# A change to a kernel

A Trainium2 kernel in raw Bass. Each change is traced through the code before it is run; then its result is given, and at the end why.

## The inputs

From the reference program:

~~~python
D_MODEL = 2048
BATCH = 1
SEQ = 256
DEPTH = 2
HEAD_DIM = 128
N_SLOTS = D_MODEL // HEAD_DIM
N_EVEN = (DEPTH + 1) // 2
N_ODD = DEPTH // 2
NSA_HEADS = 8
NSA_GROUPS = 2
NSA_HPG = NSA_HEADS // NSA_GROUPS
CMP_BLOCK = 32
CMP_STRIDE = 16
CMP_HIDDEN = 256
SEL_BLOCK = 64
SEL_TOP_N = 16
WINDOW = 512
MLA_HEADS = 8
MLA_Q_RANK = 512
MLA_KV_RANK = 256
MLA_NOPE = 128
MLA_ROPE = 64
MLA_V = 128
DSA_HEADS = 16
DSA_KV_HEADS = 4
IDX_HEADS = 16
IDX_DIM = 64
IDX_ROPE = 32
DSA_TOPK_MAX = 256
REL_BUCKETS = 32
REL_MAX_DIST = 128
FFN_HIDDEN = 4096
CONV_WIDTH = 3
ROPE_THETA = 10000.0
EPS = 1e-6
Q_BLOCK = 128
NEG = -1e30
FORCE = 1e9
EVEN_COLS = NSA_HEADS * HEAD_DIM + 6 * NSA_GROUPS * HEAD_DIM + 3 * NSA_HEADS + MLA_Q_RANK + MLA_KV_RANK + MLA_ROPE
EVEN_OUT = NSA_HEADS * HEAD_DIM + MLA_HEADS * MLA_V
ODD_COLS = DSA_HEADS * HEAD_DIM + 2 * DSA_KV_HEADS * HEAD_DIM + IDX_HEADS * IDX_DIM + IDX_DIM + IDX_HEADS
ODD_OUT = DSA_HEADS * HEAD_DIM
~~~

The reference program's inputs, by name, type and shape:

~~~text
x: float32 [1, 256, 2048]
c: float32 [1, 2048]
rel_bias: float32 [32, 16]
ada_w: float32 [2, 2, 2048, 6144]
ada_b: float32 [2, 2, 6144]
norm_g: float32 [2, 2, 2048]
ev_w_in: float32 [1, 2048, 3416]
ev_w_out: float32 [1, 2048, 2048]
nsa_qk_g: float32 [1, 2, 128]
cmp_pe: float32 [1, 2, 32, 128]
cmp_w1: float32 [1, 2, 4096, 256]
cmp_b1: float32 [1, 2, 256]
cmp_w2: float32 [1, 2, 256, 128]
cmp_b2: float32 [1, 2, 128]
mla_q_norm_g: float32 [1, 512]
mla_kv_norm_g: float32 [1, 256]
mla_w_uq: float32 [1, 512, 1536]
mla_w_ukv: float32 [1, 256, 2048]
mla_nope_g: float32 [1, 2, 128]
mla_rope_g: float32 [1, 2, 64]
od_w_in: float32 [1, 2048, 4176]
od_w_out: float32 [1, 2048, 2048]
dsa_qk_g: float32 [1, 2, 128]
ffn_w_up: float32 [2, 2048, 8192]
ffn_conv_w: float32 [2, 3, 8192]
ffn_conv_b: float32 [2, 8192]
ffn_w_down: float32 [2, 4096, 2048]
~~~

## The kernel

This version passes the check below. Parts that the changes do not touch are left out, as marked.

~~~python
import math
from contextlib import ExitStack, contextmanager
import numpy as np
import concourse.bass as bass
from concourse import mybir
F32 = mybir.dt.float32
F32R = mybir.dt.float32r
ALU = mybir.AluOpType
ACT = mybir.ActivationFunctionType
AX_X = mybir.AxisListType.X
P = 128
D = 2048
S = 256
ST = S // P
KT = D // P
# ... lines 16 to 22 left out
NCMP = S // CMP_STRIDE - 1
# ... lines 24 to 26 left out
EPS, NEG = 1e-6, -1e30
TAKEN = -3e38
E_Q, E_KV, E_GATE = 0, NSA_H * HD, NSA_H * HD + 6 * NSA_G * HD
E_CQ = E_GATE + 3 * NSA_H
E_CKV, E_KPE = E_CQ + Q_RANK, E_CQ + Q_RANK + KV_RANK
# ... lines 32 to 37 left out
O_COLS = O_IW + IDX_H
NB = 512
UK = 2
RING = 4
UNIT = UK * NB
ROWS = {}
# ... lines 44 to 99 left out
        self.handle, self.n = handle, 0
class Lane:
# ... lines 102 to 107 left out
    def after(self):
        if self.last is not None:
            self.eng.wait_ge(self.last[0].handle, self.last[1])
    @contextmanager
    def loop(self, start, end, per, tail):
        base = {s: s.n for s in per}
        assert base[tail] > 0
        self.after()
        with self.eng.Fori(start, end) as i:
            for s, k in per.items():
                s.n = base[s] + (i - start) * k
            self.last = (tail, tail.n)
            yield i
        for s, k in per.items():
            s.n = base[s] + k * (end - start)
        self.last = (tail, tail.n)
NATIVE = ("cmp", "uq", "ukv")
AHEAD = 3
def weight_plan():
    at, native, plan, skipped = 0, 0, {}, {}
# ... lines 128 to 133 left out
def trunk_program(nc, x, c, rel_bias, ada_w, ada_b, norm_g, ev_w_in, ev_w_out, nsa_qk_g, cmp_pe, cmp_w1, cmp_b1,
# ... lines 135 to 140 left out
    PAIRS_BEFORE = {(0, "in"): 0, (0, "out"): 8, (1, "in"): 16, (1, "out"): 24,
                    (2, "in"): 40, (2, "out"): 48, (3, "in"): 56, (3, "out"): 64}
    ctx = ExitStack()
    with ctx:
        def sb(name, shape, dt=F32):
            return ctx.enter_context(nc.sbuf_tensor(name, shape, dt))
        def sem(name):
            return ctx.enter_context(nc.semaphore(name))
        def sig(name):
            return Signal(sem(name))
        x_sb = sb("x_sb", [P, ST, D])
        with nc.sbuf_tensor("hT", [P, KT, S], F32) as hT:
# ... lines 153 to 155 left out
        acc = sb("acc", [P, 3, D])
        aring = sb("aring", [P, 2, D])
        ring_hi = sb("ring_hi", [P, RING, UNIT], F32R)
        with nc.sbuf_tensor("ring", [P, RING, UNIT], F32) as ring:
            pass
        ring_lo = sb("ring_lo", [P, RING, UNIT], F32R)
        con = sb("con", [P, C_COLS])
        prm = sb("prm", [P, PRM])
# ... lines 164 to 173 stand in the diff
        sm = sb("sm", [P, 3, 2])
        rw = sb("rw", [P, 3, 2])
        cbias = sb("cbias", [P, ST, NCMP, NSA_H])
        gs = sb("gs", [P, 3])
        NORMED = ST * O_COLS
        SPLIT = NORMED + ST * D
        def layout(*tensors):
            with ExitStack() as region:
                return [region.enter_context(nc.sbuf_tensor(*t)) for t in tensors]
        wide, side, kT, kpT, qT, knT, qpT, L, PT = layout(
            ("wide", [P, NORMED], F32),
            ("side", [P, 7168], F32),
            ("kT", [P, 4, S], F32), ("kpT", [ROPE, S], F32), ("qT", [P, 2, S], F32), ("knT", [P, 2, S], F32),
# ... lines 187 to 192 stand in the diff
                                   ("act_hi", [P, FT, S], F32R))
        _, cbuf, sgate, rtmp = layout(("below_cbuf", [P, SPLIT + KT * S], F32),
# ... lines 195 to 204 left out
        xn = side[:, 0:ST * D].rearrange("p (t n) -> p t n", t=ST)
# ... lines 206 to 236 left out
            return 4 * (u // 2) + 3 + u % 2
        params_in = sem("params_in")
# ... lines 239 to 245 stand in the diff
        pe_s, act_s, dve_s, pool_s = sig("pe_s"), sig("act_s"), sig("dve_s"), sig("pool_s")
        ada_used = sig("ada_used")
        acc_clear = sig("acc_clear")
        cols_done = sig("cols_done")
        hi_ok, lo_ok = sig("hi_ok"), sig("lo_ok")
# ... lines 251 to 253 left out
        cs_ok, ones_ok = sig("cs_ok"), sig("ones_ok")
        modc_ok = sig("modc_ok")
        xsq, xsd, xn_ok = sig("xsq"), sig("xsd"), sig("xn_ok")
# ... lines 257 to 260 left out
        res_out = sig("res_out")
        up_conv, up_silu, up_pair = sig("up_conv"), sig("up_silu"), sig("up_pair")
        cw_ok, gconv = sig("cw_ok"), sig("gconv")
# ... lines 264 to 276 left out
        def _(sp):
            def row_load(r, at, src):
                n = src.shape[0]
                sp.dma_start(rows[at:at + n, r, :], src).then_inc(rows_in, 16)
# ... lines 281 to 294 left out
            for dst, src in ((con[:, :], k_con), (hot, k_hot), (negrow, k_neg), (tbl, rel_bias),
# ... lines 296 to 298 left out
                sp.dma_start(dst, src).then_inc(params_in, 16)
            sp.dma_start(x_sb[:, :, :], x.rearrange("o (t p) n -> p (o t) n", p=P)).then_inc(x_in, 16)
            def unit(idx, u, src, dst):
                if not (isinstance(idx, int) and idx < RING):
                    sp.wait_ge(unit_used.handle, idx - (RING - 1))
                sp.dma_start(dst, src).then_inc(landed[u % RING], 16)
            def matrix(first, w, units, c0, n, idx_extra=0):
                for u in range(units):
                    g = first + u
                    src = wsrc(w, u * UK, UK, c0, n).rearrange("(k p) n -> p k n", p=P)
# ... lines 309 to 344 left out
            for b in range(4):
                sp.wait_ge(res_out.handle, 3 * 4 + b + 1)
# ... lines 347 to 396 stand in the diff
        EV_UNITS += [("mla", h) for h in range(MLA_H)]
        OD_UNITS = [("dsa", h) for h in range(DSA_H)]
# ... lines 399 to 418 left out
        EVA, ODA = Att("ev", EV_UNITS), Att("od", OD_UNITS)
        LAG = 2
        S_B, T_B, O_B, Q_B = 0, 2, 4, 6
# ... lines 422 to 430 left out
        def pe_attention(pe, lane, att):
            units, qh = att.units, att.qh
            def queries(n):
# ... lines 434 to 438 left out
                if q >= (1 if kind == "mla" else 2):
                    pe.wait_ge(att.q_ok.handle, q if kind == "mla" else q - 1)
# ... lines 441 to 450 left out
            def logits(n):
                q, b = qh[n], S_B + n % 2
                kind, h = units[n]
                pe.wait_ge(att.q_ok.handle, q + 1)
                if n >= 2:
                    pe.wait_ge(att.l_ok.handle, n - 1)
# ... lines 457 to 474 left out
            def output(n):
                kind, h = units[n]
                b = T_B + n % 2
                pe.wait_ge(att.w_ok.handle, n + 1)
                if n >= 2:
                    pe.wait_ge(att.pt_ok.handle, n - 1)
# ... lines 481 to 489 left out
            def values(n):
# ... lines 491 to 493 left out
                if first and q >= 2:
                    pe.wait_ge(att.o_out.handle, q - 1)
                pe.wait_ge(att.pt_ok.handle, n + 1)
# ... lines 497 to 500 left out
                else:
# ... lines 502 to 505 left out
                    late = ps[:, O_B + q % 2, P:S]
# ... lines 507 to 524 left out
        def _(pe):
            lane = Lane(pe)
            def wait_unit(u, extra=0):
                pe.wait_ge(landed[u % RING], extra * 4 + 16 * (u // RING + 1))
# ... lines 529 to 546 left out
                ins = nc.tensor.matmul(ps[:, b, :], con[:, C_FLIP:C_FLIP + P], wide[:, b * 512:(b + 1) * 512], start=True, stop=True)
            lane.done(ins, flipped)
# ... lines 549 to 563 stand in the diff
                        pe.wait_ge((hT_act if b % 2 == 0 else hT_dve).handle, 8 * n + 2 * ((b - 4) // 2 + 1))
                    for k in range(2):
                        for t in range(ST):
                            ins = nc.tensor.transpose(ps[:, 4 + b % 4, k * S + t * P:k * S + (t + 1) * P],
                                                      xn[:, t, (2 * b + k) * P:(2 * b + k + 1) * P], ident)
                    lane.done(ins, xT)
            h_parts = ((lambda k: hT_hi[:, k, :]), (lambda k: hT_lo[:, k, :]))
            act_parts = ((lambda k: act_hi[:, k, :]), (lambda k: act_lo[:, k, :]))
            def rows_block(name, first, units, n, bank, left, extra=0, pairs_before=None):
                for u in range(units):
# ... lines 574 to 576 left out
                    else:
                        pe.wait_ge(lo_ok.handle, extra + nth(name, first + u))
# ... lines 579 to 594 left out
            def in_proj(name, n, pairs, cols, seen):
# ... lines 596 to 598 left out
                with pe.Fori(1, pairs) as i:
                    for b in range(2):
                        pe.wait_ge(proj_out.handle, i * 2 + (seen + b - 1))
                        rows_block(name, 8 * b, 8, NB, 2 * b, h_parts, i * 16)
                unit_used.n = base + (pairs - 1) * 16
# ... lines 604 to 610 stand in the diff
            def out_side(name, n, units, left):
                rows_block(name, 0, units, NB, 0, left, pairs_before=PAIRS_BEFORE[n, "out"])
                if n % 2 == 1:
                    pe.wait_ge(up_pair.handle, 32 * (n // 2 + 1))
                gate_rows(n)
                rows_block(name, units, units, NB, 2, left)
                for b in range(2):
                    pe.wait_ge(res_out.handle, 4 * n + 1 + b)
                    rows_block(name, units * (2 + b), units, NB, 2 * b, left)
            def up(name, f):
                def one_pass(i):
                    for s in range(2):
                        if f > 0 or not isinstance(i, int):
                            pe.wait_ge(up_pair.handle, i * 8 + (32 * f + 4 * s - 4))
                        for gv in range(2):
                            for u in range(8):
                                at = 16 * s + 8 * gv + u
                                g = PLAN[name] + at
                                pe.wait_ge(lo_ok.handle, i * 32 + nth(name, at))
                                if isinstance(i, int) and at < 8:
                                    pe.wait_ge(h_lo.handle, PAIRS_BEFORE[2 * f + 1, "in"] + u + 1)
                                w_hi, w_lo = (r[:, g % RING, :].rearrange("p (k n) -> p k n", k=UK) for r in (ring_hi, ring_lo))
                                for k in range(UK):
                                    for q in range(4):
                                        o = ps[:, 4 * s + 2 * gv + q // 2, (q % 2) * S:(q % 2 + 1) * S]
                                        hi, lo = (w[:, k, q * P:(q + 1) * P] for w in (w_hi, w_lo))
                                        start, stop = u == 0 and k == 0 and q % 2 == 0, u == 7 and k == UK - 1
                                        kt = u * UK + k
                                        nc.tensor.matmul(o, hi, hT_hi[:, kt, :], start=start, stop=False, skip_group_check=True)
                                        nc.tensor.matmul(o, hi, hT_lo[:, kt, :], start=False, stop=False, skip_group_check=True)
                                        ins = nc.tensor.matmul(o, lo, hT_hi[:, kt, :], start=False, stop=stop,
                                                               skip_group_check=True)
                                lane.done(ins, unit_used)
# ... lines 644 to 646 left out
            def even_mixer():
# ... lines 648 to 659 left out
                for b in range(3):
# ... lines 661 to 664 left out
                    for k in range(2):
                        col = (E_CQ + (2 * b + k) * P) if b < 2 else E_CKV + k * P
# ... lines 667 to 709 left out
                pe.wait_ge(EVA.o_out.handle, NSA_H + MLA_H)
            def odd_mixer():
# ... lines 712 to 742 left out
                pe_attention(pe, lane, ODA)
                pe.wait_ge(ODA.o_out.handle, DSA_H)
# ... lines 745 to 752 stand in the diff
                    out_side("ev_out", n, 8, h_parts)
                elif n == 2:
# ... lines 755 to 757 left out
                else:
                    up(f"up{n // 2}", n // 2)
                    pe.wait_ge(up_pair.handle, 32 * (n // 2) + 28)
                    out_side(f"down{n // 2}", n, 16, act_parts)
        @block.scalar
        def _(act):
            lane = Lane(act)
            def run(sig_, out_, in_, f, chain=False, **kw):
                if chain:
                    lane.after()
# ... lines 768 to 777 stand in the diff
            act.wait_ge(flipped.handle, 1)
            for b in range(8):
                run(bias_ok, bias[:, 2 * b:2 * b + 2, :], ps[:, b, :].rearrange("p (h s) -> p h s", h=2), ACT.Copy)
            def high(name, u, extra=0, w=UNIT):
                g = PLAN[name] + u
                act.wait_ge(landed[g % RING], extra * 4 + 16 * (g // RING + 1))
                run(hi_ok, ring_hi[:, g % RING, 0:w], ring[:, g % RING, 0:w], ACT.Copy)
            def highs(name, u0, u1, extra=0, w=UNIT):
# ... lines 786 to 799 stand in the diff
                        act.wait_ge(xT.handle, 8 * n + b + 1)
                        for k in range(2):
                            kt = 2 * b + k
                            run(hT_act, hT[:, kt, :], ps[:, 4 + b % 4, k * S:(k + 1) * S], ACT.Identity,
                                bias=modc[:, 0, kt:kt + 1], scale=modc[:, 1, kt:kt + 1])
                        act.wait_ge(hT_act.handle, hT_act.n)
                    else:
                        act.wait_ge(hT_dve.handle, 8 * n + b + 1)
                    run(h_hi, hT_hi[:, 2 * b:2 * b + 2, :], hT[:, 2 * b:2 * b + 2, :], ACT.Copy)
# ... lines 809 to 828 left out
            def out_side(name, n, units, next_name):
                for u in range(units):
                    if n % 2 == 1:
                        act.wait_ge(up_pair.handle, 32 * (n // 2) + turns_for(u))
# ... lines 833 to 837 left out
                    else:
                        run(h_hi, hT_hi[:, 2 * u:2 * u + 2, :], hT[:, 2 * u:2 * u + 2, :], ACT.Copy)
                        if u >= AHEAD:
                            high(name, u)
                highs(name, units, units + AHEAD)
# ... lines 843 to 849 stand in the diff
                run(sig_, scr[:, 0:width], src, ACT.Square, chain=True, scale=width ** -0.5, accum_out=st[:, col:col + 1])
            def attention(att):
                units, qh = att.units, att.qh
                def queries(n):
                    if n >= len(units) or n not in att.first_of:
                        return
                    q = qh[n]
                    kind, h = units[n]
                    act.wait_ge(att.q_raw.handle, q + 1)
                    if q >= 2:
                        act.wait_ge(att.s_ok.handle, att.last_of[q - 2] + 1)
                    bank = Q_B if kind == "mla" else Q_B + q % 2
                    if kind == "mla":
                        run(None, qpT[:, q % 2, :], ps[0:ROPE, Q_B + 1, 0:S], ACT.Copy, scale=(HD + ROPE) ** -0.5)
                        run(None, knT[:, q % 2, :], ps[:, Q_B, S:2 * S], ACT.Copy, scale=prm[:, ROWS["nope_g"][0] + 1:ROWS["nope_g"][0] + 2])
                    g = {"dsa": 1, "mla": 2}.get(kind, 0)
                    run(att.q_ok, qT[:, q % 2, :], ps[:, bank, 0:S], ACT.Copy, scale=gs[:, g:g + 1])
                def exps(n):
                    kind, h = units[n]
                    act.wait_ge(att.l_ok.handle, n + 1)
                    for t, off, nk in ((1, 0, S), (0, S, P)):
                        if kind == "cmp":
                            off, nk = t * NCMP, NCMP
                        run(att.p_ok if t == 0 else None, L[:, n % 3, off:off + nk], L[:, n % 3, off:off + nk], ACT.Exp,
                            bias=nmx[:, n % 3, t:t + 1], accum_out=sm[:, n % 3, t:t + 1])
                def probs(n):
                    kind, h = units[n]
                    act.wait_ge(att.t_ok.handle, n + 1)
                    if n >= 2:
                        act.wait_ge(att.o_ok.handle, n - 1)
                    if kind == "cmp":
                        run(att.pt_ok, PT[0:NCMP, n % 2, 0:S], ps[0:NCMP, T_B + n % 2, 0:S], ACT.Copy)
                    else:
                        run(att.pt_ok, PT[:, n % 2, :], ps[:, T_B + n % 2, 0:3 * P], ACT.Copy)
                queries(0)
                for n in range(len(units) + LAG):
                    queries(n + 1)
                    if n < len(units):
                        exps(n)
                    if n >= LAG:
                        probs(n - LAG)
            def even_mixer():
# ... lines 892 to 904 left out
                for b in range(2):
                    run(ek_ok, kT[:, 2 * b:2 * b + 2, :], ps[:, 4 + b, :].rearrange("p (k s) -> p k s", k=2), ACT.Copy,
                        scale=prm[:, ROWS["nsa_g"][0] + 1:ROWS["nsa_g"][0] + 2])
                for b in range(3):
                    act.wait_ge(ek_T.handle, 3 + b)
                    for k in range(2):
                        col = ROWS["qn_g"][0] + 2 * b + k
# ... lines 912 to 914 left out
                for a in range(2):
                    act.wait_ge(unit_used.handle, PLAN["cmp"] + 8 * (a + 1))
                    for hc in range(2):
                        col = ROWS["b1"][0] + 2 * a + hc
                        run(hid_ok, hid[:, a, hc, :], ps[:, 2 * a + hc, 0:NSA_G * NCMP], ACT.Gelu_apprx_tanh, bias=prm[:, col:col + 1])
                act.wait_ge(kc_T.handle, 1)
                for g in range(NSA_G):
                    run(kc_sq, scr[0:NCMP, g * HD:(g + 1) * HD], ps[0:NCMP, 4, g * HD:(g + 1) * HD], ACT.Square, scale=HD ** -0.5,
                        accum_out=st[0:NCMP, 60 + g:61 + g])
# ... lines 924 to 931 left out
                for t in range(ST):
                    for h in range(MLA_H):
                        q0 = h * (HD + ROPE)
                        for j, (src, wd) in enumerate(((qf[:, t, q0:q0 + HD], HD), (qf[:, t, q0 + HD:q0 + HD + ROPE], ROPE),
                                                       (kvf[:, t, h * 2 * HD:h * 2 * HD + HD], HD))):
                            run(mla_sq, msq[:, 0:wd], src, ACT.Square, chain=True, scale=wd ** -0.5,
                                accum_out=st[:, 24 * t + 8 * j + h:24 * t + 8 * j + h + 1])
# ... lines 939 to 944 left out
                act.wait_ge(EVA.o_out.handle, NSA_H + MLA_H)
            def odd_mixer():
# ... lines 947 to 952 left out
                for b in range(2):
                    run(dk_ok, kT[:, 2 * b:2 * b + 2, :], ps[:, 4 + b, :].rearrange("p (k s) -> p k s", k=2), ACT.Copy,
                        scale=prm[:, ROWS["dsa_g"][0] + 1:ROWS["dsa_g"][0] + 2])
# ... lines 956 to 970 left out
                act.wait_ge(ODA.o_out.handle, DSA_H)
            def up_tile(f, before, r, s, extra=0):
                q, b = BANK_TURNS[r], r % 2
                if not (isinstance(extra, int) and f == 0 and before < 2):
                    act.wait_ge(up_pair.handle, extra + (32 * f + before - 1))
# ... lines 976 to 979 left out
                act.wait_ge(gconv.handle, extra + (32 * f + before + 1))
                run(up_silu, sgate[:, b, :], cbuf[:, b, 0, :], ACT.Silu)
            def up(name, f):
                def one_pass(i):
                    for s in range(2):
                        first = isinstance(i, int) and s == 0
                        for u in range(16):
                            if not (first and u < AHEAD):
                                high(name, 16 * s + u, i * 32)
                            if not first and u % 3 == 2 and u < 12:
                                if u == 2:
                                    act.wait_ge(cw_ok.handle, i * 4 + (16 * f + 2 * s))
                                    act.wait_ge(unit_used.handle, i * 32 + (PLAN[name] + 16 * s))
                                up_tile(f, 4 * s - 4 + u // 3, u // 3, 1 - s, i * 8)
# ... lines 994 to 997 left out
                act.wait_ge(cw_ok.handle, 16 * (f + 1))
# ... lines 999 to 1014 left out
        def _(dve):
            lane = Lane(dve)
            v = nc.vector
            def put(ins, sig_=None):
                lane.done(ins, sig_ if sig_ is not None else dve_s)
# ... lines 1020 to 1025 left out
            put(v.tensor_tensor(cbias[:, :, :, :].rearrange("p t j h -> p (t j) h"),
                                ps[:, 3, 0:ST * NCMP * NSA_H].rearrange("p (a h) -> p a h", h=NSA_H),
                                con[:, C_CMASK:C_VALID].unsqueeze(2).broadcast_to([P, ST * NCMP, NSA_H]), ALU.add), cb_ok)
            lane.after()
# ... lines 1030 to 1065 stand in the diff
                put(v.tensor_tensor(ring_lo[:, g, 0:w], ring[:, g, 0:w], ring_hi[:, g, 0:w].bitcast(F32), ALU.subtract), lo_ok)
            def lows(name, u0, u1, extra=0, w=UNIT):
                for u in range(u0, u1):
                    low(name, u, extra, w)
# ... lines 1070 to 1075 left out
            def modulate(n):
                dve.wait_ge(cols_done.handle, n + 1)
# ... lines 1078 to 1081 left out
                before = PAIRS_BEFORE[n, "in"]
                for b in range(1, 8, 2):
                    dve.wait_ge(xT.handle, 8 * n + b + 1)
                    for k in range(2):
                        kt = 2 * b + k
                        put(v.tensor_scalar(hT[:, kt, :], ps[:, 4 + b % 4, k * S:(k + 1) * S], modc[:, 1, kt:kt + 1],
                                            modc[:, 0, kt:kt + 1], ALU.mult, ALU.add), hT_dve)
                    if b > 1:
# ... lines 1090 to 1095 stand in the diff
                dve.wait_ge(unit_used.handle, PLAN[name] + units * (b + 1))
                cols = slice(b * NB, (b + 1) * NB)
# ... lines 1098 to 1103 left out
            def out_side(name, n, units, next_name):
                before = PAIRS_BEFORE[n, "out"]
                for u in range(units):
# ... lines 1107 to 1110 left out
                    if u >= AHEAD:
                        low(name, u)
# ... lines 1113 to 1154 stand in the diff
                put(v.tensor_tensor(a, x1, cos, ALU.mult))
                put(v.tensor_tensor(b, x2, sin, ALU.mult))
                put(v.tensor_tensor(c_, x1, sin, ALU.mult))
                put(v.tensor_tensor(d_, x2, cos, ALU.mult))
                lane.after()
                put(v.tensor_tensor(x1, a, b, ALU.subtract))
# ... lines 1161 to 1167 stand in the diff
                    dve.wait_ge(att.s_ok.handle, n + 1)
                    if n >= 3:
                        dve.wait_ge(att.t_ok.handle, n - 2)
                    lane.after()
                    src = ps[:, S_B + n % 2, :]
# ... lines 1173 to 1187 left out
                def weights(n):
                    kind, h = units[n]
                    dve.wait_ge(att.p_ok.handle, n + 1)
# ... lines 1191 to 1193 left out
                    if kind in ("cmp", "slc", "win"):
                        col = E_GATE + 3 * h + ("cmp", "slc", "win").index(kind)
# ... lines 1196 to 1202 left out
                def output(n):
# ... lines 1204 to 1206 left out
                    dve.wait_ge(att.o_ok.handle, n + 1)
                    put(v.tensor_copy(hT[:, q, :], ps[:, O_B + q % 2, 0:S]), att.o_out)
                for n in range(len(units) + 5):
                    if n < len(units):
                        logits(n)
                    if 0 <= n - 1 < len(units):
# ... lines 1213 to 1218 stand in the diff
                dve.wait_ge(ev_sq.handle, 31)
                put(v.reciprocal(st[:, 0:30], st[:, 0:30]))
# ... lines 1221 to 1237 left out
                for a in range(2):
                    for g in range(NSA_G):
                        for hh in range(2):
                            src = ps[:, 6 + a, g * S + 16 * hh:g * S + 16 * hh + 240].rearrange("p (j l) -> p j l", l=16)
# ... lines 1242 to 1251 left out
                put(v.reciprocal(st[0:NCMP, 60:62], st[0:NCMP, 60:62]))
                lane.after()
# ... lines 1254 to 1261 stand in the diff
                put(v.reciprocal(st[:, 0:48], st[:, 0:48]))
                lane.after()
                for t in range(ST):
# ... lines 1265 to 1275 left out
                    tmp = [L[:, :, :].rearrange("p b s -> p (b s)")[:, j * 256:(j + 1) * 256].rearrange("p (h d) -> p h d", h=MLA_H)
                           for j in range(4)]
# ... lines 1278 to 1284 stand in the diff
                for t in range(ST):
                    iq3 = od[:, t, O_IQ:O_IK].rearrange("p (h d) -> p h d", h=IDX_H)
# ... lines 1287 to 1328 left out
                        put(v.match_replace(work, m8, cur, TAKEN))
                        cur = work
# ... lines 1331 to 1337 stand in the diff
                for gv in range(2):
                    for tap in range(2):
# ... lines 1340 to 1345 left out
                dve.wait_ge(up_silu.handle, extra + (32 * f + before + 1))
                lane.after()
# ... lines 1348 to 1365 stand in the diff
                        put(v.tensor_copy(cw_now[:, s, 0:3, :, :], cw4[:, :, :, four(i, 8, 4 * s)]), cw_ok)
                        put(v.tensor_copy(cw_now[:, s, 3, :, :], cb3[:, :, four(i, 8, 4 * s)]), cw_ok)
                        for u in range(16):
                            if not (first and u < AHEAD):
                                low(name, 16 * s + u, i * 32)
                            if not first and u % 3 == 2 and u < 12:
# ... lines 1372 to 1388 stand in the diff
                    even_mixer()
                    out_side("ev_out", n, 8, "up0")
# ... lines 1391 to 1410 left out
~~~

## The check

Each version is built for the chip and then run in the instruction-level simulator with its race detector on. The run must end, and the outputs must be finite and agree with the reference within bounds. A version can fail by a data race, a semaphore race, a deadlock, NaN or inf, wrong values, a read of memory that it has not written, or a refusal by the build. The simulator fills memory that was never written with NaN and refuses most reads of bytes that still belong to an earlier tile.

## Change 1, to the kernel above

~~~diff
--- before.py
+++ after.py
@@ -164,10 +164,10 @@
         ropeg = sb("ropeg", [P, 2 * ROPE])
         ones = sb("ones", [P, P])
         cs = sb("cs", [P, KT])
-        cs_now = sb("cs_now", [P, 4])
+        cs_now = sb("cs_now", [P, 6])
         cw_now = sb("cw_now", [P, 2, 4, 2, 4])
         modc = sb("modc", [P, 2, KT])
-        xst = sb("xst", [P, 2])
+        xst = sb("xst", [P, 4, ST])
         st = sb("st", [P, 64])
         mx = sb("mx", [P, 3, 2])
         nmx = sb("nmx", [P, 3, 2])
@@ -187,6 +187,7 @@
             ("qpT", [ROPE, 2, S], F32),
             ("L", [P, 3, 3 * P], F32),
             ("PT", [P, 2, 3 * P], F32))
+        _, first_ring = layout(("below_first_ring", [P, NORMED + 7168], F32), ("first_ring", [P, 2, D], F32))
         _, hT_hi = layout(("below_hT_hi", [P, SPLIT], F32), ("hT_hi", [P, KT, S], F32R))
         actF, = layout(("actF", [P, FT * S], F32))
         act_lo, _, act_hi = layout(("act_lo", [P, FT, S], F32R), ("below_act_hi", [P, NORMED - FT * S], F32),
@@ -239,7 +240,7 @@
         x_in = sem("x_in")
         rows_in = sem("rows_in")
         landed = [sem(f"landed{s}") for s in range(RING)]
-        ada_landed = [sem(f"ada_landed{s}") for s in range(2)]
+        ada_landed = [sem(f"ada_landed{s}") for s in range(4)]
         toep_out, toep_in, out_stored = sem("toep_out"), sem("toep_in"), sem("out_stored")
         acc_bias = sem("acc_bias")
         unit_used = sig("unit_used")
@@ -347,50 +348,61 @@
                 sp.dma_start(out.rearrange("o (t p) n -> p (o t) n", p=P)[:, :, b * NB:(b + 1) * NB],
                              x_sb[:, :, b * NB:(b + 1) * NB]).then_inc(out_stored, 16)
             sp.wait_ge(out_stored, 64)
-        GROUPS = [(-1, (0, 1)), (0, (2, 0, 1)), (1, (2, 0, 1)), (2, (2, 0, 1)), (3, (2,))]
-        def sub_of(g, third):
-            return g if third == 2 else g + 1
-        def first_ada(g):
-            return {-1: 0, 0: 32, 1: 80, 2: 128, 3: 176}[g]
+        FIRST_MOD = 2 * KT
+        MOD_PASSES = (3, 4, 4, 4)
+        ONE, TWO = [(0, 1, 0), (1, 1, 0)], [(0, 2, 0), (1, 2, 0), (0, 2, 1), (1, 2, 1)]
+        GATE4 = [(2, 4, k) for k in range(4)]
+        MOD_PASS = (GATE4 + ONE, GATE4 + TWO, GATE4 + ONE, GATE4)
+        MOD_REST = ([(2, k) for k in range(12, KT)] + [(t, k) for k in range(3, KT) for t in (0, 1)],
+                    [(t, k) for k in range(8, KT) for t in (0, 1)],
+                    [(t, k) for k in range(4, KT) for t in (0, 1)], [])
+        GATE_UNITS = (3 * 6 + 4, 4 * 8, 4 * 6, KT)
+        def first_mod(n):
+            return FIRST_MOD + 3 * KT * n
+        def mod_slot(m):
+            if m < FIRST_MOD:
+                return (aring[:, m % 4, :] if m % 4 < 2 else first_ring[:, m % 4 - 2, :]), ada_landed[m % 4], m // 4
+            return aring[:, m % 2, :], ada_landed[m % 2], FIRST_MOD // 4 + (m - FIRST_MOD) // 2
+        CLEARED = (2, 5, 8, 11, 12)
         @block.gpsimd
         def _(pool):
             lane = Lane(pool)
             lane.done(nc.gpsimd.memset(ones[:, :], 1.0), ones_ok)
-            n_bias = 0
-            for g, thirds in GROUPS:
-                if g >= 0:
-                    if len(thirds) > 1:
-                        pool.wait_ge(cols_done.handle, g + 1)
-                    if g > 0:
-                        pool.wait_ge(res_out.handle, 4 * g)
+            def clear(n, thirds):
                 for t in thirds:
                     lane.done(nc.gpsimd.memset(acc[:, t, :], 0.0), acc_clear)
                 lane.after()
                 for t in thirds:
-                    n = sub_of(g, t)
-                    pool.dma_start(acc[0:1, t, :], ada_b[n // 2, n % 2:n % 2 + 1, t * D:(t + 1) * D]).then_inc(acc_bias, 16)
-                    n_bias += 1
-                k = len(thirds)
-                per = 2 * k
-                def units(i, skip=0):
-                    for j in range(per):
-                        kk, t = divmod(j, k)
-                        n = sub_of(g, thirds[t])
-                        m = first_ada(g) + j
-                        if not (isinstance(i, int) and m < 2):
-                            pool.wait_ge(ada_used.handle, i * per + (m - 1))
-                        row = i * (2 * P) + kk * P
-                        w = ada_w[n // 2, n % 2]
-                        src = w[row:row + P, thirds[t] * D:(thirds[t] + 1) * D] if isinstance(row, int) \
-                            else w[bass.ds(row, P), thirds[t] * D:(thirds[t] + 1) * D]
-                        pool.dma_start(aring[:, j % 2, :], src).then_inc(ada_landed[j % 2], 16)
-                if g < 0:
-                    units(0)
-                    with pool.Fori(1, KT // 2) as i:
-                        units(i)
-                else:
-                    with pool.Fori(0, KT // 2) as i:
-                        units(i)
+                    m = n if t == 2 else n + 1
+                    pool.dma_start(acc[0:1, t, :], ada_b[m // 2, m % 2:m % 2 + 1, t * D:(t + 1) * D]).then_inc(acc_bias, 16)
+            def load(m, n, t, k, extra=0):
+                slot, landed_, _ = mod_slot(m)
+                slots = 4 if m < FIRST_MOD else 2
+                if not (isinstance(extra, int) and m < slots):
+                    pool.wait_ge(ada_used.handle, extra + (m - slots + 1))
+                l = n if t == 2 else n + 1
+                w = ada_w[l // 2, l % 2]
+                src = w[k * P:(k + 1) * P, t * D:(t + 1) * D] if isinstance(k, int) else w[bass.ds(k * P, P), t * D:(t + 1) * D]
+                pool.dma_start(slot, src).then_inc(landed_, 16)
+            clear(-1, (0, 1))
+            def first_pass(i):
+                for j in range(4):
+                    load(j, -1, j % 2, i * 2 + j // 2, i * 4)
+            first_pass(0)
+            with pool.Fori(1, KT // 2) as i:
+                first_pass(i)
+            for n in range(4):
+                if n < 3:
+                    pool.wait_ge(cols_done.handle, n + 1)
+                if n > 0:
+                    pool.wait_ge(res_out.handle, 4 * n)
+                clear(n, (2, 0, 1) if n < 3 else (2,))
+                per = len(MOD_PASS[n])
+                with pool.Fori(0, MOD_PASSES[n]) as i:
+                    for j, (t, step, k) in enumerate(MOD_PASS[n]):
+                        load(first_mod(n) + j, n, t, i * step + k, i * per)
+                for j, (t, k) in enumerate(MOD_REST[n]):
+                    load(first_mod(n) + per * MOD_PASSES[n] + j, n, t, k)
         EV_UNITS = []
         for h in range(NSA_H):
             EV_UNITS += [("cmp", h), ("slc", h), ("win", h)]
@@ -549,15 +561,15 @@
             pe.wait_ge(bias_ok.handle, 8)
             def modulation(n):
                 pe.wait_ge(ones_ok.handle, 1)
-                pe.wait_ge(ada_used.handle, first_ada(n - 1) + (32 if n == 0 else 48))
+                pe.wait_ge(ada_used.handle, first_mod(n))
                 for t in range(2):
                     for j in range(KT):
                         ins = nc.tensor.matmul(ps[:, 7, t * KT + j:t * KT + j + 1], acc[:, t, j * P:(j + 1) * P], ones[:, 0:1],
                                                start=True, stop=True)
                 lane.done(ins, cols_done)
-            def normed(n):
+            def normed(n, banks):
                 pe.wait_ge(xn_ok.handle, 2 * (n + 1))
-                for b in range(8):
+                for b in banks:
                     if b == 3:
                         pe.wait_ge(modc_ok.handle, 2 * (n + 1))
                     if b >= 4:
@@ -604,7 +616,7 @@
                 pe.wait_ge(proj_out.handle, seen + 2 * pairs - 1)
                 rows_block(name, 16 * pairs, 8, cols - 2 * pairs * NB, 0, h_parts)
             def gate_rows(n):
-                pe.wait_ge(ada_used.handle, first_ada(n) + (48 if n < 3 else 16))
+                pe.wait_ge(ada_used.handle, first_mod(n) + GATE_UNITS[n])
                 for j in range(4):
                     ins = nc.tensor.matmul(ps[:, 4 + j, :], ones[:, :], acc[:, 2, j * NB:(j + 1) * NB], start=True, stop=True)
                 lane.done(ins, gate_red)
@@ -745,8 +757,12 @@
             for n in range(4):
                 if n > 0:
                     pe.wait_ge(gate_ok.handle, 4 * n)
-                modulation(n)
-                normed(n)
+                if n > 0:
+                    modulation(n)
+                normed(n, range(3))
+                if n == 0:
+                    modulation(n)
+                normed(n, range(3, 8))
                 if n == 0:
                     in_proj("ev_in", n, 3, E_COLS, 0)
                     even_mixer()
@@ -768,10 +784,17 @@
                 ins = nc.scalar.activation(out_, in_, f, **kw)
                 if sig_ is not None:
                     lane.done(ins, sig_)
+            def x_squares(b, scratch=sgate):
+                for t in range(ST):
+                    run(xsq, scratch[:, 0:2, :].rearrange("p b s -> p (b s)"), x_sb[:, t, b * NB:(b + 1) * NB], ACT.Square, chain=True,
+                        scale=D ** -0.5, accum_out=xst[:, b, t:t + 1])
             act.wait_ge(prm_ok.handle, 4)
             run(cs_ok, cs[:, :], prm[:, ROWS["c"][0]:ROWS["c"][0] + KT], ACT.Silu)
             act.wait_ge(rev_ok.handle, 1)
             act.dma_start(toeplitz, rev).then_inc(toep_out, 16)
+            act.wait_ge(x_in, 16)
+            for b in range(4):
+                x_squares(b, hT)
             act.wait_ge(toep_out, 16)
             act.dma_start(wide[:, 0:SLOTS * S].rearrange("p (h s) -> p h s", h=SLOTS),
                           bass.AP(toeplitz.tensor, 0, [[1, P], [REV, SLOTS], [1, S]])).then_inc(toep_in, 16)
@@ -786,14 +809,11 @@
                 for u in range(u0, u1):
                     high(name, u, extra, w)
             def normed(n):
-                if n == 0:
-                    act.wait_ge(x_in, 16)
-                else:
+                if n > 0:
                     act.wait_ge(res_out.handle, 4 * n)
-                for t in range(ST):
-                    run(xsq, xn[:, t, :], x_sb[:, t, :], ACT.Square, scale=D ** -0.5, accum_out=xst[:, t:t + 1])
+                    x_squares(3)
                 act.wait_ge(xsd.handle, 2 * n + 1)
-                run(xsq, xst[:, :], xst[:, :], ACT.Sqrt)
+                run(xsq, xst[:, 0, :], xst[:, 0, :], ACT.Sqrt)
                 act.wait_ge(modc_ok.handle, 2 * (n + 1))
                 for b in range(8):
                     if b % 2 == 0:
@@ -843,7 +863,12 @@
                 act.wait_ge(gate_red.handle, n + 1)
                 for j in range(4):
                     run(gate_ok, acc[:, 2, j * NB:(j + 1) * NB], ps[:, 4 + j, :], ACT.Copy)
-                highs(name, units + AHEAD, 4 * units)
+                highs(name, units + AHEAD, units + AHEAD + 5)
+                for b in range(3):
+                    if n < 3:
+                        act.wait_ge(res_out.handle, 4 * n + b + 1)
+                        x_squares(b)
+                    highs(name, (b + 1) * units + AHEAD + 5, min((b + 2) * units + AHEAD + 5, 4 * units))
                 if next_name is not None:
                     highs(next_name, 0, AHEAD)
             def squares(sig_, col, src, width):
@@ -1030,36 +1055,51 @@
             for j, (name, sc) in enumerate((("nsa_g", HD ** -0.5), ("dsa_g", HD ** -0.5), ("nope_g", (HD + ROPE) ** -0.5))):
                 put(v.tensor_scalar(gs[:, j:j + 1], prm[:, ROWS[name][0]:ROWS[name][0] + 1], sc, None, ALU.mult))
             dve.wait_ge(cs_ok.handle, 1)
-            def ada_unit(j, thirds, m0, extra, col):
-                m = m0 + j
-                dve.wait_ge(ada_landed[m % 2], extra * 8 + 16 * (m // 2 + 1))
-                lane.after()
-                t = thirds[j % len(thirds)]
-                put(v.scalar_tensor_tensor(acc[:, t, :], aring[:, m % 2, :], col, acc[:, t, :], ALU.mult, ALU.add), ada_used)
-            def ada_group(g, thirds):
-                dve.wait_ge(acc_clear.handle, {-1: 2, 0: 5, 1: 8, 2: 11, 3: 12}[g])
-                dve.wait_ge(acc_bias, 16 * {-1: 2, 0: 5, 1: 8, 2: 11, 3: 12}[g])
-                k = len(thirds)
-                with lane.loop(0, KT // 2, {ada_used: 2 * k, dve_s: 1}, ada_used) if ada_used.n > 0 else first_loop(k) as i:
+            def mod_unit(m, t, col, extra=0):
+                slot, landed_, before = mod_slot(m)
+                dve.wait_ge(landed_, extra * (4 if m < FIRST_MOD else 8) + 16 * (before + 1))
+                lane.after()
+                put(v.scalar_tensor_tensor(acc[:, t, :], slot, col, acc[:, t, :], ALU.mult, ALU.add), ada_used)
+            def sums_cleared(n):
+                dve.wait_ge(acc_clear.handle, CLEARED[n + 1])
+                dve.wait_ge(acc_bias, 16 * CLEARED[n + 1])
+            def first_sums():
+                sums_cleared(-1)
+                def one_pass(i):
                     lane.after()
-                    put(v.tensor_copy(cs_now[:, 0:2], cs[:, bass.ds(i * 2, 2)]))
-                    for j in range(2 * k):
-                        ada_unit(j, thirds, first_ada(g), i * (2 * k), cs_now[:, j // k:j // k + 1])
-            @contextmanager
-            def first_loop(k):
-                put(v.tensor_copy(cs_now[:, 0:2], cs[:, 0:2]))
-                for j in range(2 * k):
-                    ada_unit(j, (0, 1), 0, 0, cs_now[:, j // k:j // k + 1])
-                with lane.loop(1, KT // 2, {ada_used: 2 * k, dve_s: 1}, ada_used) as i:
-                    yield i
+                    put(v.tensor_copy(cs_now[:, 0:2], cs[:, 0:2] if isinstance(i, int) else cs[:, bass.ds(i * 2, 2)]))
+                    for j in range(4):
+                        mod_unit(j, j % 2, cs_now[:, j // 2:j // 2 + 1], i * 4)
+                one_pass(0)
+                with lane.loop(1, KT // 2, {ada_used: 4, dve_s: 1}, ada_used) as i:
+                    one_pass(i)
+            def loop_cs(n, i):
+                k = len(MOD_PASS[n]) // 2 - 2
+                lane.after()
+                for at, c_ in ((0, 4), (4, k)):
+                    if c_ > 0:
+                        put(v.tensor_copy(cs_now[:, at:at + c_], cs[:, 0:c_] if isinstance(i, int) else cs[:, bass.ds(i * c_, c_)]))
+            def loop_unit(n, j, i):
+                t, _, k = MOD_PASS[n][j]
+                at = k if t == 2 else 4 + k
+                mod_unit(first_mod(n) + j, t, cs_now[:, at:at + 1], i * len(MOD_PASS[n]))
+            rest_at = [0] * 4
+            def rest_unit(n):
+                j = rest_at[n]
+                if j < len(MOD_REST[n]):
+                    t, k = MOD_REST[n][j]
+                    mod_unit(first_mod(n) + len(MOD_PASS[n]) * MOD_PASSES[n] + j, t, cs[:, k:k + 1])
+                    rest_at[n] += 1
             def normed(n):
-                dve.wait_ge(xsq.handle, 3 * n + 2)
-                put(v.tensor_scalar(xst[:, :], xst[:, :], EPS, None, ALU.add), xsd)
-                dve.wait_ge(xsq.handle, 3 * n + 3)
-                put(v.reciprocal(xst[:, :], xst[:, :]), xsd)
-                lane.after()
-                put(v.tensor_scalar(xn[:, 0, :], x_sb[:, 0, :], xst[:, 0:1], None, ALU.mult), xn_ok)
-                put(v.tensor_scalar(xn[:, 1, :], x_sb[:, 1, :], xst[:, 1:2], None, ALU.mult), xn_ok)
+                dve.wait_ge(xsq.handle, 9 * n + 8)
+                put(v.tensor_tensor(xst[:, 0:2, :], xst[:, 0:2, :], xst[:, 2:4, :], ALU.add))
+                lane.after()
+                put(v.scalar_tensor_tensor(xst[:, 0, :], xst[:, 0, :], EPS, xst[:, 1, :], ALU.add, ALU.add), xsd)
+                dve.wait_ge(xsq.handle, 9 * n + 9)
+                put(v.reciprocal(xst[:, 0, :], xst[:, 0, :]), xsd)
+                lane.after()
+                put(v.tensor_scalar(xn[:, 0, :], x_sb[:, 0, :], xst[:, 0, 0:1], None, ALU.mult), xn_ok)
+                put(v.tensor_scalar(xn[:, 1, :], x_sb[:, 1, :], xst[:, 0, 1:2], None, ALU.mult), xn_ok)
             def low(name, u, extra=0, w=UNIT):
                 g = (PLAN[name] + u) % RING
                 dve.wait_ge(hi_ok.handle, extra + nth(name, u))
@@ -1090,6 +1130,8 @@
                         low_hT(before, b - 2)
                     low_hT(before, b - 1)
                 low_hT(before, 7)
+            def due(u, units, per):
+                return (u + 1) * per // units > u * per // units
             def residual(name, n, units, b):
                 if b == 0:
                     dve.wait_ge(gate_ok.handle, 4 * (n + 1))
@@ -1113,42 +1155,41 @@
                     if n % 2 == 1 and u % 2 == 1 and u < 8:
                         q = BANK_TURNS[u // 2]
                         up_tile(n // 2, 28 + u // 2, u // 2, 1, actF[:, (28 + q) * S:(29 + q) * S])
-                lows(name, units, units + AHEAD + 2)
+                late = len(MOD_REST[n]) - rest_at[n]
+                def more(u0, u1):
+                    for u in range(u0, u1):
+                        low(name, u)
+                        if due(u - units, 5 * units // 2, late):
+                            rest_unit(n)
+                more(units, units + AHEAD + 2)
                 residual(name, n, units, 0)
-                lows(name, units + AHEAD + 2, 2 * units + AHEAD)
+                more(units + AHEAD + 2, 2 * units + AHEAD)
                 residual(name, n, units, 1)
-                lows(name, 2 * units + AHEAD, 3 * units + AHEAD)
+                more(2 * units + AHEAD, 3 * units + AHEAD)
                 residual(name, n, units, 2)
-                lows(name, 3 * units + AHEAD, 4 * units)
+                more(3 * units + AHEAD, 4 * units)
                 if next_name is not None:
                     lows(next_name, 0, AHEAD)
                 residual(name, n, units, 3)
-            def due(u, units, per):
-                return (u + 1) * per // units > u * per // units
             def in_proj(name, n, pairs, cols):
-                thirds, m0, per = (2, 0, 1), first_ada(n), 12
-                dve.wait_ge(acc_clear.handle, {0: 5, 2: 11}[n])
-                dve.wait_ge(acc_bias, 16 * {0: 5, 2: 11}[n])
+                per = len(MOD_PASS[n])
+                sums_cleared(n)
                 def one_pass(i):
-                    lane.after()
-                    put(v.tensor_copy(cs_now[:, 0:4], cs[:, 0:4] if isinstance(i, int) else cs[:, bass.ds(i * 4, 4)]))
+                    loop_cs(n, i)
                     j = 0
                     for u in range(16):
                         if not (isinstance(i, int) and u < AHEAD):
                             low(name, u, i * 16)
                         if due(u, 16, per):
-                            ada_unit(j, thirds, m0, i * per, cs_now[:, j // 3:j // 3 + 1])
+                            loop_unit(n, j, i)
                             j += 1
                 one_pass(0)
-                with lane.loop(1, pairs, {dve_s: 1, lo_ok: 16, ada_used: per}, ada_used) as i:
+                with lane.loop(1, pairs, {dve_s: 2, lo_ok: 16, ada_used: per}, ada_used) as i:
                     one_pass(i)
-                j = per * pairs
                 for u in range(8):
                     low(name, 16 * pairs + u, w=UK * (cols - 2 * pairs * NB))
-                    if j < 3 * KT - LATE and due(u, 8, 3 * KT - LATE - per * pairs):
-                        ada_unit(j, thirds, m0, 0, cs[:, j // 3:j // 3 + 1])
-                        j += 1
-            LATE = 6
+                    if u % 2 == 1 and rest_at[n] < GATE_UNITS[n] - per * pairs:
+                        rest_unit(n)
             def rotate(x1, x2, cos, sin, tmp, sig_):
                 a, b, c_, d_ = tmp
                 lane.after()
@@ -1161,7 +1202,7 @@
                 put(v.tensor_tensor(x2, c_, d_, ALU.add), sig_)
             def scale_heads(x3, r, heads, sig_):
                 put(v.tensor_tensor(x3, x3, r.unsqueeze(2).broadcast_to([P, heads, x3.shape[2]]), ALU.mult), sig_)
-            def attention(att, out_slot):
+            def attention(att, n_sub, every):
                 units, qh = att.units, att.qh
                 def logits(n):
                     kind, h = units[n]
@@ -1213,6 +1254,8 @@
                         weights(n - 1)
                     if 0 <= n - 4 < len(units):
                         output(n - 4)
+                    if n % every == every - 1:
+                        rest_unit(n_sub)
             def even_mixer():
                 dve.wait_ge(ev_sq.handle, 30)
                 put(v.tensor_scalar(st[:, 0:30], st[:, 0:30], EPS, None, ALU.add), ev_var)
@@ -1254,8 +1297,6 @@
                 for g in range(NSA_G):
                     put(v.tensor_scalar(kc[:, g * HD:(g + 1) * HD], ps[0:NCMP, 4, g * HD:(g + 1) * HD], st[0:NCMP, 60 + g:61 + g],
                                         None, ALU.mult), kc_ok)
-                for j in range(3 * KT - LATE, 3 * KT):
-                    ada_unit(j, (2, 0, 1), first_ada(0), 0, cs[:, j // 3:j // 3 + 1])
                 dve.wait_ge(mla_sq.handle, 48)
                 put(v.tensor_scalar(st[:, 0:48], st[:, 0:48], EPS, None, ALU.add), mla_var)
                 dve.wait_ge(mla_sq.handle, 49)
@@ -1278,7 +1319,7 @@
                     rotate(q3[:, :, HD:HD + H2], q3[:, :, HD + H2:HD + ROPE], cos, sin, tmp, mla_nrm)
                 lows("ev_out", 0, AHEAD)
                 dve.wait_ge(bias_ok.handle, 8)
-                attention(EVA, None)
+                attention(EVA, 0, 3)
             def odd_mixer():
                 Hf = IDX_ROPE // 2
                 dve.wait_ge(proj_out.handle, 16)
@@ -1331,7 +1372,7 @@
                 lane.after()
                 put(v.tensor_scalar(selm, iwk, TAKEN / 2, NEG, ALU.is_gt, ALU.mult))
                 lows("od_out", 0, AHEAD)
-                attention(ODA, None)
+                attention(ODA, 2, 3)
             def up_tile(f, before, r, s, dst, extra=0):
                 q, b = BANK_TURNS[r], r % 2
                 dve.wait_ge(up_conv.handle, extra + (32 * f + before + 1))
@@ -1348,18 +1389,14 @@
                 put(v.tensor_tensor(dst, sgate[:, b, :], cbuf[:, b, 1, :], ALU.mult), up_pair)
             def up(name, f):
                 n = 2 * f + 1
-                thirds = (2, 0, 1) if n < 3 else (2,)
-                k = 4 * len(thirds)
+                per = len(MOD_PASS[n])
                 cw4 = prm[:, CW_COL + f * 6 * FT:CW_COL + (f + 1) * 6 * FT].rearrange("p (j g t) -> p j g t", j=3, g=2)
                 cb3 = prm[:, CB_COL + f * 2 * FT:CB_COL + (f + 1) * 2 * FT].rearrange("p (g t) -> p g t", g=2)
-                count = {1: 8, 3: 12}[n]
-                dve.wait_ge(acc_clear.handle, count)
-                dve.wait_ge(acc_bias, 16 * count)
+                sums_cleared(n)
                 def four(i, step, at):
                     return slice(at, at + 4) if isinstance(i, int) else bass.ds(i * step + at, 4)
                 def one_pass(i):
-                    lane.after()
-                    put(v.tensor_copy(cs_now[:, 0:4], cs[:, four(i, 4, 0)]))
+                    loop_cs(n, i)
                     j = 0
                     for s in range(2):
                         first = isinstance(i, int) and s == 0
@@ -1372,17 +1409,19 @@
                                 at = 4 * s - 4 + BANK_TURNS[u // 3]
                                 dst = actF[:, at * S:(at + 1) * S] if isinstance(i, int) else actF[:, bass.ds(i * (8 * S) + at * S, S)]
                                 up_tile(f, 4 * s - 4 + u // 3, u // 3, 1 - s, dst, i * 8)
-                            if due(u, 16, k // 2):
-                                ada_unit(j, thirds, first_ada(n), i * k, cs_now[:, j // len(thirds):j // len(thirds) + 1])
+                            if due(u, 16, per // 2):
+                                loop_unit(n, j, i)
                                 j += 1
                 one_pass(0)
-                with lane.loop(1, 4, {dve_s: 1 + 8 * 3, cw_ok: 4, gconv: 8, up_pair: 8, lo_ok: 32, ada_used: k}, ada_used) as i:
+                with lane.loop(1, 4, {dve_s: (2 if n < 3 else 1) + 8 * 3, cw_ok: 4, gconv: 8, up_pair: 8, lo_ok: 32, ada_used: per}, ada_used) as i:
                     one_pass(i)
                 lows(f"down{f}", 0, AHEAD)
-            ada_group(-1, (0, 1))
+            normed(0)
+            first_sums()
             lows("ev_in", 0, AHEAD)
             for n in range(4):
-                normed(n)
+                if n > 0:
+                    normed(n)
                 modulate(n)
                 if n == 0:
                     in_proj("ev_in", n, 3, E_COLS)
~~~

### Trace

1. Hunks in order.
 - `cs_now` grows from 4 to 6 columns; `xst` from `[P, 2]` to `[P, 4, ST]`.
 - New alias `first_ring`, `[P, 2, D]`, at offset NORMED+7168.
 - `ada_landed` has 4 semaphores instead of 2.
 - Pool: GROUPS becomes a first phase (32 loads, 4 slots) and four phases of `MOD_PASS` loops plus `MOD_REST`.
 - PE: `modulation(0)` moves between `normed(0, range(3))` and `range(3, 8)` (banks 4 to 7); `gate_rows` waits for `GATE_UNITS`.
 - ACT: squares go by 512-column block, scratch `hT` at the start and `sgate` later; `xsq` counts 9 per sublayer; `highs` in `out_side` is split.
 - DVE: `mod_unit`, `loop_cs`, `rest_unit`; `normed(0)` precedes `first_sums`; rest units sit in attention and `out_side`.

2. Space. `xst` adds 24 bytes and `cs_now` 8 per partition. NORMED = 2·4176 = 8352, so `first_ring` spans words 15520 to 19616. The main layout ends at 16544+256+512+512+512+1152+768 = 20256, so the alias does not extend the region.

3. What does `first_ring` overlap? `kT`, `kpT`, `qT`, `knT`, `qpT`, `L`, 128 words of `PT`, and `hT_hi` (12448 to 16544) in its last 1024 words. ACT writes `hT_hi` only after `modc_ok`, hence after `cols_done`, for which PE waits `ada_used >= first_mod(0)` = 32. Every DVE read of `first_ring` has completed by then. The attention buffers come later still. `cbuf` starts at 16544 and `sgate` at about 17568, inside the ring; this is why the first squares take `hT` as scratch. The addresses of `rows`, `hot`, `tbl` and `rev` are in lines left out.

4. First phase slots. Pass i, load j: wait `ada_used >= 4i + j - 3`, the count at which unit 4i+j-4 has left the slot. Pass 0 skips it, pass 1 waits 1, 2, 3, 4, pass 7 waits 25 to 28. DVE waits `landed >= 16i + 16`. Each semaphore has one DMA in flight, and the full 16 is awaited, as the Trainium skill's DMA page asks.

5. Second phase. m = 32 uses `aring[0]`, last used by m = 28; the wait is 31. `before` = 8 + 0, so DVE waits 144 after 8·16 = 128. m = 33 waits 32 on slot 1, last used by 29. A loop pass adds `per` loads, `per/2` per semaphore, 8·per increments: `extra * 8` agrees. Semaphores 2 and 3 are no longer used.

6. Do the units add up? n=0: 3·6 = 18, rest 4+26 = 30, total 48. n=1: 32+16 = 48. n=2: 24+24 = 48. n=3: 16. `first_mod` gives 32, 80, 128, 176. Indices: n=0 gate k = 4i+k covers 0..11, rest 12..15; thirds 0 and 1 take k = 0..2, rest 3..15. n=1 takes 2i, 2i+1, so 0..7, rest 8..15. n=2 takes 0..3, rest 4..15. Nothing is doubled or missed.

7. `loop_cs`: k = 1, 2, 1, 0, so columns 4 and 5 at most, within 6. It puts two copies, one for n=3; the loops declare `dve_s: 2` in `in_proj`, and `(2 if n < 3 else 1) + 24` in `up`. Both agree. Each `mod_unit` calls `lane.after()` before it reads the scalar, which covers the stale-scalar hazard that the Trainium skill's VectorE page describes.

8. Are rest units all issued before they are awaited? n=0: `in_proj` tail u = 1, 3, 5, 7 gives 4, reaching 22 = GATE_UNITS[0]. Attention runs 24+8+5 = 37 trips, n%3==2 gives 12. Late = 14, spread by `due(u - 8, 20, 14)` up to u = 27, before 32. n=2: tail limit 24-24 = 0; attention 21 trips gives 7; late 17, done by u = 27. n=1: late 16 over 40 of 48. n=3: late 0, `due` false. `modulation(n+1)` then finds 80, 128, 176. Past the range `due` may be true, but `rest_unit` tests the length.

9. Does a rest unit collide with the gate? Rest units after the gate use thirds 0 and 1; PE reads `acc[:, 2]` and ACT overwrites it. Those are disjoint. Pool clears 0 and 1 only after `cols_done >= n+1`, and third 2 after `res_out >= 4n`. Counts 2, 5, 8, 11, 12 match the clears of 2, 3, 3, 3, 1.

10. `xsq`: 8 squares and one Sqrt per n; DVE waits 9n+8 and 9n+9. `xsd` still gets two per n. `xst` add, then (x+EPS)+y with `lane.after()` between, makes the mean over four blocks of 512. Blocks 0 to 2 of sublayer n+1 are squared in `out_side(n)` after `res_out >= 4n+b+1`; the next `residual` writes other columns. The old `xst` scalars were read by DVE before those residuals.

11. `sgate` scratch: on odd n the last DVE read is in `up_tile` at u = 7, before `residual` 0, so `res_out` orders it. On even n, `knT` and `qpT` were read by PE before the out projection, ordered through `unit_used` and `res_out`. Writes chain through `lane.after()`.

12. Deadlock in `out_side`? units = 8: ACT does highs to 15, then waits `res_out` 4n+1. High 15 needs units 0..11 used; DVE has lowered 0..12 before residual 0, and PE runs 8..15 into bank 2 without waiting on `res_out`. Residual 0 needs only units 0..7 used and `gate_ok`, which ACT gave earlier. Next, highs 16..23: high 23 needs low 19, after residual 1, which needs unit_used 16 and lows to 15; highs to 22 free lows to 18. It proceeds. The last block mirrors this; `min(..., 32)` leaves no gap. With units = 16 the same offsets hold.

13. Start-up cycle? DVE `normed(0)` waits 8 squares (x_in, after `rev_ok`, given earlier by DVE), then ACT's Sqrt, which follows the bias copies; these need PE's flip and the DMA round trip, neither shown to need DVE's later work. PE transposes b = 0..2 into banks 4 to 6 after `bias_ok` 8, then `modulation` in bank 7, and b = 3 waits `modc_ok`. No bank is shared in time.

14. Does moving `xn` earlier race? DVE writes `side[0:4096]` after Sqrt, whose ACT place is after the `flipped` wait. That wait follows `toep_out`, so the rev DMA has been read by then, wherever `rev` sits. The `hT` scratch is written before `toep_out`; whether `rev` is there lies in lines left out, and no printed line places it so. ACT and DVE rewrite `hT` only after `modc_ok` or transposes, which follow the squares.

15. Weighing: counters, slots, thirds and orders close. The riskiest new access is the early DMA into `first_ring`; against `hT_hi` it closes with `pe.wait_ge(ada_used.handle, first_mod(n))`. The residue is start-up temporaries with addresses not shown. The forecast is a pass.

Verdict before the run: it passes the check (chance of passing: 80 in 100).

### Result

The version passed the check.

## Why change 1 passed

A near version failed with a data race:

~~~text
RaceCondition: Single-core race (core 0)
WRITE(sgate) without proper synchronization with prior op WRITE(first_ring) that updates ada_landed3 to 16, but this WRITE only waited on ada_landed3 >= 0. The prior op is SDMA packets on SWDGE queue 0 (qPoolDynamic) engines 0,1,2,3,4,5,6,7,8,9,10,11,12,13,14,15 (#5 on engine 0).
Prior Instruction I-1815 :  PL DMACopy out=[dt.float32@first_ring_set+2048:[[4096, 128], [1, 2048]]] in=[dt.float32@in_ada_w_set+788480:[[6144, 128], [1, 2048]]] queue=qPoolDynamic mode=Copy oob_is_err=True cce_op=AluOpType.bypass single_packet=False ant_dge_precooked=False  update:S[ada_landed3]+=16
[cut]
~~~

From that version to this one:

~~~diff
--- before.py
+++ after.py
@@ -785,7 +785,7 @@
                 if sig_ is not None:
                     lane.done(ins, sig_)
-            def x_squares(b):
+            def x_squares(b, scratch=sgate):
                 for t in range(ST):
-                    run(xsq, sgate[:, :, :].rearrange("p b s -> p (b s)"), x_sb[:, t, b * NB:(b + 1) * NB], ACT.Square, chain=True,
+                    run(xsq, scratch[:, 0:2, :].rearrange("p b s -> p (b s)"), x_sb[:, t, b * NB:(b + 1) * NB], ACT.Square, chain=True,
                         scale=D ** -0.5, accum_out=xst[:, b, t:t + 1])
             act.wait_ge(prm_ok.handle, 4)
@@ -795,5 +795,5 @@
             act.wait_ge(x_in, 16)
             for b in range(4):
-                x_squares(b)
+                x_squares(b, hT)
             act.wait_ge(toep_out, 16)
             act.dma_start(wide[:, 0:SLOTS * S].rearrange("p (h s) -> p h s", h=SLOTS),
~~~

The easiest place to break is the start-up squares. Pool's first four loads skip the `ada_used` wait, so the load with m = 3 goes into `first_ring[:, 1, :]` early. That slot begins at word 15520 + 2048 = 17568. The near version's message puts `sgate` on the same bytes: `WRITE(sgate)` against `WRITE(first_ring)`, in `first_ring_set+2048`, with `ada_landed3` going to 16. Source offset 788480 = 128·6144 + 2048, which is third 1, row block 1, exactly load 3.

The near version squared into `sgate` at start-up. ACT had waited on `prm_ok`, `rev_ok` and `x_in`, none of which says anything about `ada_landed3`; the message reports `>= 0`. The message as printed cuts off the writing instruction, but the repair redirects only those start-up squares and passes, so the write is one of them.

The line that holds now is `x_squares(b, hT)`: the discarded squares go to `hT`, which is rewritten only after the statistics are consumed. Later squares default to `sgate`, but follow `res_out`, long after `modulation(0)` waited for 32 `ada_used`.

The deciding rule comes from the message: an engine's write and another engine's DMA write to aliased bytes need a wait that orders them, even when one result is scratch. What the near version would corrupt on a chip is not run; a square landing on a loaded weight row would spoil the sums.

The trace in hindsight. Step 3 decided it: it placed `sgate` inside the ring and named `hT` as the reason the first squares are safe. Step 15 ranks the early DMA into `first_ring` as the riskiest new access, and the near run broke on that very DMA; the step closes it only against `hT_hi`, while the partner in the race was `sgate`, which step 3 had covered.

No false count was found, but step 3's list is incomplete: `act_hi` runs from NORMED = 8352 to 16544 with 32 tiles of 256, so its last 1024 words also lie under `first_ring`; it is filled only in the odd sublayers, long after the ring's last read; and `rtmp`, words 18080 to 19104, lies under it too, first written in `residual`, also after that read. Recounted: the ends 19616 and 20256, loads 48, 48, 48 and 16, late units 14, 16 and 17, waits 144 and 31.

Steps 3, 13 and 14 rest in part on left-out lines: the addresses of `rows`, `hot`, `tbl` and `rev`, and who raises `rev_ok`. The pass settles those doubts for the simulator: no race with the `hT` scratch or the early ring loads, and no start-up cycle. The chip is not run.

To carry over. When a change lays an early-filled DMA ring over existing buffers, list every buffer under it, scratch outputs included, and find for each write made during the fill a wait that orders it with the load.
